# A change to a kernel

A Trainium2 kernel in Tile for eight cores. Each change is traced through the code before it is run; then its result is given, and at the end why.

## The inputs

From the reference program:

~~~python
D_MODEL = 1024
BATCH = 1
SEQ = 2048
DEPTH = 1
GLA_HEADS = 4
GLA_VAL_WIDTH = D_MODEL // 2
GLA_DV = GLA_VAL_WIDTH // GLA_HEADS
GLA_DK = GLA_DV // 2
GLA_KEY_WIDTH = GLA_HEADS * GLA_DK
GLA_GATE_RANK = 16
GLA_TAU = 16.0
GLA_CHUNK = 64
ATT_WIDTH = D_MODEL - GLA_VAL_WIDTH
ATT_HEAD_DIM = 64
ATT_HEADS = ATT_WIDTH // ATT_HEAD_DIM
ROT_DIM = ATT_HEAD_DIM // 4
ROPE_THETA = 500000.0
DILATED_PATTERNS = ((128, 1), (512, 4), (2048, 16))
MIX_WIDTH = GLA_VAL_WIDTH + ATT_WIDTH
IN_WIDTH = 2 * GLA_KEY_WIDTH + 2 * GLA_VAL_WIDTH + 2 * GLA_GATE_RANK + 3 * ATT_WIDTH
MOE_GROUPS = 4
MOE_EXPERTS_PER_GROUP = 8
MOE_N_EXPERTS = MOE_GROUPS * MOE_EXPERTS_PER_GROUP
MOE_TOP_K = 2
MOE_D_FF = D_MODEL // 2
MOE_BLOCK = 128
EPS = 1e-6
NEG_INF = -1e30
kernel_name = 'hybrid_gla_dilated_attn_hier_moe'
_drawn_inputs = setup_float32
def setup_float32(seed: int = 0) -> dict:
    key = jax.random.key(0)
    ks = jax.random.split(key, 18)
    def nrm(k, shape, scale):
        return jax.random.normal(k, shape, jnp.float32) * scale
    return {
        'x': nrm(ks[0], (BATCH, SEQ, D_MODEL), 1.0),
        'norm1_w': 1.0 + nrm(ks[1], (DEPTH, D_MODEL), 0.02),
        'w_in': nrm(ks[2], (DEPTH, D_MODEL, IN_WIDTH), D_MODEL ** -0.5),
        'gla_fwd_gate_w': nrm(ks[3], (DEPTH, GLA_GATE_RANK, GLA_KEY_WIDTH), GLA_GATE_RANK ** -0.5),
        'gla_fwd_gate_b': nrm(ks[4], (DEPTH, GLA_KEY_WIDTH), 0.1),
        'gla_bwd_gate_w': nrm(ks[5], (DEPTH, GLA_GATE_RANK, GLA_KEY_WIDTH), GLA_GATE_RANK ** -0.5),
        'gla_bwd_gate_b': nrm(ks[6], (DEPTH, GLA_KEY_WIDTH), 0.1),
        'gla_norm_w': 1.0 + nrm(ks[7], (DEPTH, GLA_DV), 0.02),
        'w_out': nrm(ks[8], (DEPTH, MIX_WIDTH, D_MODEL), MIX_WIDTH ** -0.5),
        'norm2_w': 1.0 + nrm(ks[9], (DEPTH, D_MODEL), 0.02),
        'router_group_w': nrm(ks[10], (DEPTH, D_MODEL, MOE_GROUPS), D_MODEL ** -0.5),
        'router_group_b': nrm(ks[11], (DEPTH, MOE_GROUPS), 0.01),
        'router_expert_w': nrm(ks[12], (DEPTH, MOE_GROUPS, D_MODEL, MOE_EXPERTS_PER_GROUP), D_MODEL ** -0.5),
        'router_expert_b': nrm(ks[13], (DEPTH, MOE_GROUPS, MOE_EXPERTS_PER_GROUP), 0.01),
        'expert_w_gate': nrm(ks[14], (DEPTH, MOE_N_EXPERTS, D_MODEL, MOE_D_FF), D_MODEL ** -0.5),
        'expert_w_up': nrm(ks[15], (DEPTH, MOE_N_EXPERTS, D_MODEL, MOE_D_FF), D_MODEL ** -0.5),
        'expert_w_down': nrm(ks[16], (DEPTH, MOE_N_EXPERTS, MOE_D_FF, D_MODEL), MOE_D_FF ** -0.5),
        'final_norm_w': 1.0 + nrm(ks[17], (D_MODEL,), 0.02),
    }
def setup_float32(seed=0):
    import zlib
    import numpy as np
    out = dict(_drawn_inputs(seed))
    spreads = {}
    factors = {'router_group_b': 4.781, 'router_expert_b': 3.526, 'final_norm_w': 2.877}
    for name, (base, spread) in spreads.items():
        noise = np.random.default_rng([zlib.crc32(name.encode()), seed]).standard_normal(out[name].shape)
        drawn = base * np.exp(spread * noise) if base else spread * noise
        out[name] = __import__('jax').numpy.asarray(drawn.astype(out[name].dtype))
    for name, factor in factors.items():
        out[name] = (out[name] * factor).astype(out[name].dtype)
    return out
def setup_inputs():
    return {k: jnp.asarray(v).astype(jnp.bfloat16) for k, v in setup_float32(0).items()}
~~~

## The kernel

This version passes the check below.

~~~python
from contextlib import ExitStack
import numpy as np
import concourse.bass as bass
from concourse import mybir
from concourse.libnrt import PhysicalAddress, get_dma_mask_from_physical, logical_to_physical_core_id
G = [list(range(8))]
AF = mybir.ActivationFunctionType
OP = mybir.AluOpType
AX = mybir.AxisListType
BF = mybir.dt.bfloat16
F32 = mybir.dt.float32
U32 = mybir.dt.uint32
I32 = mybir.dt.int32
SYNC = mybir.DependencyClass.Sync
DATA = mybir.DependencyReason.DATA
CAP = 100
CELL = 64
def input_shard_spec():
    ax = ("core_a", "core_b", "hbm")
    s = (None, ax, None, None)
    return {"x": (None, ax, None), "expert_w_gate": s, "expert_w_up": s, "expert_w_down": s}
def _bf16_consts():
    p = np.arange(128)[:, None]
    q = np.arange(128)[None, :]
    c = {}
    c["trif"] = (p <= q).astype(np.float32) - (p <= 63)
    c["trib"] = (p >= q).astype(np.float32) - (p >= 64)
    ex = np.zeros((128, 4))
    ex[:, 0] = (np.arange(128) <= 63)
    ex[:, 1] = (np.arange(128) > 63)
    ex[:, 2] = (np.arange(128) >= 64)
    ex[:, 3] = (np.arange(128) < 64)
    c["ex"] = ex
    c["maskf"] = (p <= q)
    c["maskb"] = (p >= q)
    w = np.arange(256)[None, :]
    c["band"] = ((w - p) >= 0) & ((w - p) <= 128)
    c["ustrict"] = (p < q)
    c["ones"] = np.ones((128, 128))
    c["iota"] = np.broadcast_to(np.arange(CAP)[None, :], (128, CAP))
    v = np.zeros((128, 8, 4, 4))
    v[:, :, :, 0] = np.arange(8)[None, :, None]
    v[:, :, :, 1] = np.arange(128)[:, None, None]
    v[:, :, :, 3] = 1.0
    c["vals0"] = v.reshape(128, -1)
    c["vals1"] = v.reshape(128, -1)
    return c
def _f32_consts():
    c = {}
    half = 8
    inv = 500000.0 ** (-(np.arange(0, 16, 2, dtype=np.float32) / 16.0))
    t = np.arange(16)[None, :, None] * 128 + np.arange(128)[:, None, None]
    ang = t.astype(np.float32) * inv[None, None, :].astype(np.float32)
    c["cos"] = np.cos(ang).reshape(128, -1)
    c["sin"] = np.sin(ang).reshape(128, -1)
    r = np.ones((128, 4, 8))
    r[:, :, 0] = 0
    c["reset"] = r.reshape(128, -1)
    c["eps"] = np.full((128, 1), 1e-6)
    c["iota8"] = np.broadcast_to(np.arange(8)[None, :], (128, 8))
    c["mhalf"] = np.full((128, 2), -0.5)
    c["mln8"] = np.full((128, 1), -np.log(8.0))
    return c
def _blob(nc, pool, consts, dt, name, eng, npdt):
    n = sum(v.shape[1] for v in consts.values())
    arr = np.concatenate([np.asarray(v, dtype=np.float32) for v in consts.values()], axis=1)
    dram = nc.inline_tensor(np.ascontiguousarray(arr.astype(npdt)), name=name + "_tab")
    t = pool.tile([128, n], dt, name=name)
    eng.dma_start(out=t[:], in_=dram[:, :])
    out, o = {}, 0
    for k, v in consts.items():
        out[k] = t[:, o:o + v.shape[1]]
        o += v.shape[1]
    return out
def kernel(tc, ins, outs):
    import ml_dtypes
    nc = tc.nc
    V, S, P, T, SP = nc.vector, nc.scalar, nc.gpsimd, nc.tensor, nc.sync
    st = ExitStack()
    per = st.enter_context(tc.sbuf_pool(name="per", bufs=1))
    dp = st.enter_context(tc.tile_pool(name="dram", bufs=1, space=bass.MemoryType.DRAM))
    pid = SP.partition_id()
    x = ins["x"][0]
    idt = nc.inline_tensor(np.eye(128).astype(ml_dtypes.bfloat16), name="ident_tab")
    ident = per.tile([128, 128], BF, name="ident")
    mh = per.tile([128, 8], F32, name="mh")
    P.memset(mh[:], -0.5)
    zr = per.tile([128, 512], BF, name="zr")
    V.memset(zr[:], 0.0)
    h_ = per.tile([128, 2, 1024], F32, name="h")
    MRa = per.tile([64, 8, 256], BF, name="MRa")
    wo = per.tile([128, 4, 1024], BF, name="wo")
    qs = ExitStack()
    Q = qs.enter_context(tc.sbuf_pool(name="q", bufs=1))
    MX = Q.tile([128, 2048], BF, name="MX")
    MRg_ = Q.tile([64, 8, 256], BF, name="MRg")
    MRg = MRg_[:]
    MG = Q.tile([128, 4, 256], BF, name="MG")
    wog = Q.tile([128, 4, 1024], BF, name="wog")
    gs = ExitStack()
    GP = gs.enter_context(tc.sbuf_pool(name="g", bufs=1))
    us = ExitStack()
    U = us.enter_context(tc.sbuf_pool(name="u", bufs=1))
    ps_stack = ExitStack()
    ps = ps_stack.enter_context(tc.psum_pool(name="ps", bufs=2))
    psx_ = ExitStack()
    psx = psx_.enter_context(tc.psum_pool(name="psx", bufs=3))
    def nosync(a, b):
        tc.add_manual_dep(a.ins, b.ins.name, mybir.DependencyInfo(mybir.DependencyClass.NoSync, DATA), reason="order")
    xo = Q.tile([128, 2, 1024], BF, name="xo")
    SP.dma_start(out=xo[:], in_=x.rearrange("(t p) d -> p t d", p=128))
    SP.dma_start(out=ident[:], in_=idt[:, :])
    n1 = per.tile([128, 8], BF, name="n1")
    SP.dma_start(out=n1[:], in_=ins["norm1_w"][0].rearrange("(p k) -> p k", k=8))
    for i in range(8):
        wu = ps.tile([128, 512], F32, name="wu", tag="mm")
        T.matmul(wu[:], lhsT=zr[:, 0:128], rhs=zr[:], start=True, stop=True)
    n1f = per.tile([128, 8], F32, name="n1f")
    V.tensor_copy(n1f[:], n1[:])
    ss = per.tile([128, 2], F32, name="ss")
    msg = U.tile([128, 2, 1026], BF, name="msg")
    uall = []
    for t in range(2):
        jk = U.tile([128, 1024], BF, name="junk")
        S.activation(jk[:], xo[:, t], AF.Square, accum_out=ss[:, t:t + 1])
        V.tensor_copy(msg[:, t, 1024:1025], ss[:, t:t + 1])
        V.tensor_tensor(msg[:, t, 1025:1026], ss[:, t:t + 1], msg[:, t, 1024:1025], op=OP.subtract)
        pt = psx.tile([128, 8, 128], BF, name="pt", tag="mx")
        xk = xo[:, t].rearrange("p (d k) -> p k d", k=8)
        for k in range(8):
            T.transpose(pt[:, k, :], xk[:, k, :], ident[:])
        V.tensor_tensor(msg[:, t, 0:1024].rearrange("p (k f) -> p k f", k=8), pt[:],
                        n1f[:].unsqueeze(2).to_broadcast([128, 8, 128]), op=OP.mult)
        ua = U.tile([128, 8, 1026], BF, name=f"uall{t}")
        uall.append(ua)
        with tc.collective(replica_groups=G, shared_outs=[ua[:]], sems=1) as cc:
            (rs,) = cc.sems
            inc = cc.remote_dma_broadcast_einops(ua[:], msg[:, t], remote_sem=rs, repeat="R p f -> S p R f")
            cc.wait_inc(rs, inc, acquire=[ua[:]])
    for i in range(24):
        wu = ps.tile([128, 512], F32, name="wu", tag="mm")
        T.matmul(wu[:], lhsT=zr[:, 0:128], rhs=zr[:], start=True, stop=True)
    rstd = per.tile([128, 2], F32, name="rstd")
    win = U.tile([128, 8, 416], BF, name="win")
    wv = ins["w_in"][0].rearrange("(p k) c -> p k c", k=8)
    hh = (pid // 2) * 64
    for dst, src, n in ((0, pid * 64 + 1568, 64), (64, pid * 64 + 2080, 64), (128, pid * 64 + 2592, 64),
                        (192, 1536, 32), (288, hh, 64), (352, hh + 256, 64), (224, pid * 64 + 512, 64)):
        sl = slice(src, src + n) if isinstance(src, int) else bass.ds(src, n)
        SP.dma_start(out=win[:, :, dst:dst + n], in_=wv[:, :, sl])
    cf = _blob(nc, per, _f32_consts(), F32, "cf", SP, np.float32)
    GW = per.tile([128, 128], BF, name="GW")
    P.memset(GW[:], 0.0)
    SP.dma_start(out=GW[64:80, 0:64], in_=ins["gla_fwd_gate_w"][0][:, bass.ds(hh, 64)])
    SP.dma_start(out=GW[80:96, 64:128], in_=ins["gla_bwd_gate_w"][0][:, bass.ds(hh, 64)])
    SP.dma_start(out=GW[96:97, 0:64], in_=ins["gla_fwd_gate_b"][:, bass.ds(hh, 64)])
    SP.dma_start(out=GW[96:97, 64:128], in_=ins["gla_bwd_gate_b"][:, bass.ds(hh, 64)])
    cb = _blob(nc, per, _bf16_consts(), BF, "cb", SP, ml_dtypes.bfloat16)
    cb["ident"] = ident[:]
    wg = U.tile([128, 8, 512], BF, name="wgate")
    SP.dma_start(out=wg[:], in_=wv[:, :, 1024:1536])
    gnw = per.tile([128, 1], BF, name="gnw")
    SP.dma_start(out=gnw[:], in_=ins["gla_norm_w"][0].rearrange("(p o) -> p o", o=1))
    ebt = nc.inline_tensor(np.arange(32, dtype=np.float32).reshape(8, 4), name="ebase_tab")
    ebase = per.tile([128, 4], F32, name="ebase")
    SP.dma_start(out=ebase[:], in_=ebt[bass.ds(pid, 1), :].to_broadcast([128, 4]))
    rw = per.tile([128, 8, 36], BF, name="rw")
    rwe = per.tile([128, 4, 8, 8], BF, name="rwe")
    rwg = per.tile([128, 8, 4], BF, name="rwg")
    SP.dma_start(out=rwe[:], in_=ins["router_expert_w"][0].rearrange("g (p k) e -> p g k e", k=8))
    SP.dma_start(out=rwg[:], in_=ins["router_group_w"][0].rearrange("(p k) g -> p k g", k=8))
    rb = per.tile([128, 36], BF, name="rb")
    SP.dma_start(out=rb[:, 0:4], in_=ins["router_group_b"][:, :].to_broadcast([128, 4]))
    SP.dma_start(out=rb[:, 4:36], in_=ins["router_expert_b"][:, :, :].rearrange("a g e -> a (g e)").to_broadcast([128, 32]))
    n2 = per.tile([128, 1024], BF, name="n2")
    SP.dma_start(out=n2[:], in_=ins["norm2_w"][:, :].to_broadcast([128, 1024]))
    fw = per.tile([128, 1024], BF, name="fw")
    SP.dma_start(out=fw[:], in_=ins["final_norm_w"][:].unsqueeze(0).to_broadcast([128, 1024]))
    RSv = per.tile([128, 2, 8], F32, name="RSv")
    stg = [dp.tile([8 * CELL, 1024], BF, name=f"stg{t}") for t in range(2)]
    dv = dp.tile([2048, 64], BF, name="dv")
    N = Q.tile([128, 16, 416], BF, name="N")
    QA = Q.tile([64, 2, 2048], BF, name="QA")
    QV = Q.tile([128, 2048], BF, name="QV")
    QG = Q.tile([128, 2, 2048], BF, name="QG")
    P.memset(QV[96:128, :], 0.0)
    P.memset(QV[96:97, :], 1.0)
    zt = U.tile([128, 1024], BF, name="zt")
    P.memset(zt[:], 0.0)
    VP = [GP.tile([128, 16, 128], BF, name=f"VP{i}") for i in range(3)]
    for i in range(3):
        P.memset(VP[i][:, :, 0:64], 1.0)
    cosv = cf["cos"].rearrange("p (t f) -> p t f", f=8)
    sinv = cf["sin"].rearrange("p (t f) -> p t f", f=8)
    eb = GP.tile([128, 2048], BF, name="eb")
    ei = GP.tile([128, 2048], BF, name="ei")
    AF_ = [GP.tile([128, 16, 128], BF, name=f"a{d}") for d in range(2)]
    em = GP.tile([128, 16, 2], F32, name="em")
    KV = GP.tile([128, 64, 16], F32, name="KV")
    sgw = Q.tile([64, 8, 256], BF, name="sgw")
    def tiles(g):
        n0 = 8 * (g % 2) + g // 2
        return slice(n0, n0 + 7, 2)
    def rtiles(g):
        n0 = 9 - 8 * (g % 2) - g // 2
        return slice(n0, n0 + 7, 2)
    def stage_a(g):
        t, r0 = g // 2, 4 * (g % 2)
        if r0 == 0:
            V.tensor_tensor(RSv[:, t], uall[t][:, :, 1024], uall[t][:, :, 1025], op=OP.add)
            V.tensor_scalar(RSv[:, t], RSv[:, t], 1.0 / 1024, 1e-6, op0=OP.mult, op1=OP.add)
            P.tensor_tensor(out=RSv[:, t], in0=RSv[:, t], in1=mh[:], op=OP.pow)
        for r in range(r0, r0 + 4):
            tt = 2 * r + t
            pn = psx.tile([128, 416], F32, name="pn", tag="mx")
            for k in range(8):
                T.matmul(pn[:], lhsT=uall[t][:, r, 128 * k:128 * k + 128], rhs=win[:, k, :], start=(k == 0), stop=(k == 7))
            if r % 2:
                S.activation(N[:, tt, :], pn[:], AF.Copy, scale=RSv[:, t, r:r + 1])
            else:
                V.tensor_scalar_mul(N[:, tt, :], pn[:], RSv[:, t, r:r + 1])
    def stage_b(g):
        tl = tiles(g)
        tn = list(range(16))[tl]
        qv = QV[:].rearrange("p (t f) -> p t f", t=16)
        qg = QG[:].rearrange("p i (t f) -> p i t f", t=16)
        qa = QA[:].rearrange("p i (t f) -> p i t f", t=16)
        SP.dma_start(out=dv[:].rearrange("(t p) d -> p t d", p=128)[:, tl], in_=N[:, tl, 128:192])
        qk = N[:, tl, 0:128].rearrange("p t (b c) -> p t b c", b=2)
        a1, a2 = qk[:, :, :, 0:8], qk[:, :, :, 8:16]
        cs = cosv[:, tl].unsqueeze(2).to_broadcast([128, 4, 2, 8])
        sn = sinv[:, tl].unsqueeze(2).to_broadcast([128, 4, 2, 8])
        rr = [Q.tile([128, 4, 2, 8], F32, name=f"r{i}") for i in range(4)]
        V.tensor_tensor(rr[0][:], a1, cs, op=OP.mult)
        V.tensor_tensor(rr[1][:], a2, sn, op=OP.mult)
        V.tensor_tensor(rr[2][:], a2, cs, op=OP.mult)
        V.tensor_tensor(rr[3][:], a1, sn, op=OP.mult)
        V.tensor_tensor(a1, rr[0][:], rr[1][:], op=OP.subtract)
        V.tensor_tensor(a2, rr[2][:], rr[3][:], op=OP.add)
        nd = Q.tile([128, 4, 2, 2, 64], BF, name="nd")
        for i in range(2):
            P.tensor_copy(out=nd[:, :, i], in_=N[:, tl, 288 + 64 * i:352 + 64 * i].unsqueeze(2).to_broadcast([128, 4, 2, 64]))
        pv = ps.tile([128, 4, 128], BF, name="pv", tag="at")
        for j in range(4):
            T.transpose(pv[:, j, :], N[:, tn[j], 128:256], ident[:])
        S.copy(qv[0:96, tl], pv[0:96])
        pg = ps.tile([128, 2, 4, 128], BF, name="pg2", tag="at")
        for i in range(2):
            for j in range(4):
                T.transpose(pg[:, i, j, :], nd[:, j, i].rearrange("p a b -> p (a b)"), ident[:])
        S.copy(qg[:, :, tl], pg[:])
        pa = ps.tile([64, 2, 4, 128], BF, name="pa2", tag="at")
        for i in range(2):
            for j in range(4):
                T.transpose(pa[:, i, j, :], N[:, tn[j], 64 * i:64 * i + 64], ident[:])
        V.tensor_copy(qa[:, :, tl], pa[:])
    def gates():
        V.tensor_scalar(ss[:], ss[:], 1.0 / 1024, 1e-6, op0=OP.mult, op1=OP.add)
        P.tensor_tensor(out=rstd[:], in0=ss[:], in1=mh[:, 0:2], op=OP.pow)
        gn = U.tile([128, 2, 512], BF, name="gn")
        for t in range(2):
            pg = psx.tile([128, 512], F32, name="pg", tag="mx")
            for k in range(8):
                T.matmul(pg[:], lhsT=msg[:, t, 128 * k:128 * k + 128], rhs=wg[:, k, :], start=(k == 0), stop=(k == 7))
            a = S.activation(gn[:, t], pg[:], AF.Silu, scale=rstd[:, t:t + 1])
        pre = S.preload_act_table_set("natural_log_exp_and_others")
        nosync(pre, a)
        gnf = per.tile([128, 1], F32, name="gnf")
        V.tensor_copy(gnf[:], gnw[:])
        pt = psx.tile([128, 4, 2, 128], BF, name="pt", tag="mx")
        for t in range(2):
            for h in range(4):
                T.transpose(pt[:, h, t, :], gn[:, t, 128 * h:128 * h + 128], ident[:])
        sgv = sgw[:].rearrange("p (h i) f -> p h i f", i=2)
        for i in range(2):
            hs = slice(64 * i, 64 * i + 64)
            V.tensor_scalar_mul(sgv[:, :, i, :], pt[hs].rearrange("p h t f -> p h (t f)"), gnf[hs])
        return pre
    def act(*a, **k):
        nosync(S.activation(*a, **k), pre)
    def stage_c(g):
        tl, rv = tiles(g), rtiles(g)
        tn = list(range(16))[tl]
        ebv, eiv = (a[:].rearrange("p (t f) -> p t f", t=16)[:, tl] for a in (eb, ei))
        qg = QG[:].rearrange("p i (t f) -> p i t f", t=16)
        pz = ps.tile([128, 4, 128], F32, name="pz", tag="mm")
        for j in range(4):
            n = tn[j]
            T.matmul(pz[:, j, :], lhsT=QV[64:128, 128 * n:128 * n + 128], rhs=GW[64:128, :], start=True, stop=True)
        az = U.tile([128, 4, 128], F32, name="az", bufs=2)
        la = U.tile([128, 4, 128], BF, name="la", bufs=2)
        act(az[:], pz[:], AF.Abs)
        act(az[:], az[:], AF.Exp, scale=-1.0)
        act(az[:], az[:], AF.Ln, bias=1.0)
        V.scalar_tensor_tensor(la[:], pz[:], 0.0, az[:], op0=OP.min, op1=OP.subtract)
        pe = ps.tile([128, 4, 2], F32, name="pe", tag="mm")
        pb = ps.tile([128, 4, 128], F32, name="pb", tag="mm")
        for j in range(4):
            T.matmul(pe[0:64, j, :], lhsT=la[:, j, 0:64], rhs=cb["ex"][:, 0:2], start=True, stop=True)
            T.matmul(pe[64:128, 3 - j, :], lhsT=la[:, j, 64:128], rhs=cb["ex"][:, 2:4], start=True, stop=True)
        for j in range(4):
            T.matmul(pb[0:64, j, :], lhsT=la[:, j, 0:64], rhs=cb["trif"], start=True, stop=True)
            T.matmul(pb[64:128, j, :], lhsT=la[:, j, 64:128], rhs=cb["trib"], start=True, stop=True)
        act(eiv, pb[:], AF.Exp, scale=-1.0 / 16)
        V.tensor_tensor(eiv, eiv, qg[:, 1, tl], op=OP.mult)
        act(em[0:64, tl, :], pe[0:64], AF.Exp, scale=1.0 / 16)
        act(em[64:128, rv, :], pe[64:128], AF.Exp, scale=1.0 / 16)
        act(ebv, pb[:], AF.Exp, scale=1.0 / 16, bias=cf["mln8"])
        V.tensor_tensor(ebv, ebv, qg[:, 0, tl], op=OP.mult)
        for d, mk in ((0, "maskf"), (1, "maskb")):
            pa = psx.tile([128, 4, 128], F32, name="pa", bufs=1)
            for j in range(4):
                nl = slice(128 * tn[j], 128 * tn[j] + 128)
                T.matmul(pa[:, j, :], lhsT=ei[64 * d:64 * d + 64, nl], rhs=eb[64 * d:64 * d + 64, nl],
                         start=True, stop=True)
            V.tensor_tensor(AF_[d][:, tl], pa[:], cb[mk].unsqueeze(1).to_broadcast([128, 4, 128]), op=OP.mult)
        kiT = U.tile([128, 4, 128], BF, name="kiT", bufs=2)
        pk = ps.tile([128, 4, 128], BF, name="pk", tag="mm")
        for j in range(4):
            n = tn[j]
            T.transpose(pk[:, j, :], ei[:, 128 * n:128 * n + 128], ident[:])
        S.copy(kiT[:], pk[:])
        pkv = ps.tile([128, 4, 64], F32, name="pkv", tag="mm")
        for j in range(4):
            n = tn[j]
            T.matmul(pkv[0:64, j, :], lhsT=kiT[:, j, 0:64], rhs=N[:, n, 224:288], start=True, stop=True)
            T.matmul(pkv[64:128, 3 - j, :], lhsT=kiT[:, j, 64:128], rhs=N[:, n, 224:288], start=True, stop=True)
        for h0, s_ in ((0, tl), (64, rv)):
            hs = slice(h0, h0 + 64)
            V.tensor_tensor(KV[hs, :, s_], pkv[hs].rearrange("p j v -> p v j"),
                            em[hs, s_, 1].unsqueeze(1).to_broadcast([64, 64, 4]), op=OP.mult)
    def vclass():
        SP.dma_start(out=VP[2][:, :, 64:128], in_=dv[:].rearrange("(p c) d -> p c d", c=16))
        for c in range(4):
            d = SP.dma_start(out=VP[1][:, 4 * c:4 * c + 4, 64:128],
                             in_=dv[:].rearrange("(b p c) d -> c p b d", b=4, c=4)[c])
        return d
    stage_a(0)
    pre = gates()
    stage_a(1)
    stage_b(0)
    stage_c(0)
    stage_a(2)
    stage_b(1)
    stage_c(1)
    stage_a(3)
    stage_b(2)
    stage_c(2)
    stage_b(3)
    vlast = vclass()
    P.tensor_copy(out=VP[0][:, :, 64:128], in_=N[:, :, 128:192])
    stage_c(3)
    chunks = [vlast, vlast]
    def held(out, in_):
        d = SP.dma_start(out=out, in_=in_)
        tc.add_manual_dep(d.ins, chunks[-2].ins.name, mybir.DependencyInfo(SYNC, DATA), reason="throttle")
        chunks.append(d)
    for t in range(2):
        for i in range(4):
            held(stg[t][128 * i:128 * i + 128, :], zt[:])
    held(wog[:], ins["w_out"][0, 0:512].rearrange("(c p) d -> p c d", p=128))
    held(wo[:], ins["w_out"][0, 512:1024].rearrange("(c p) d -> p c d", p=128))
    P.tensor_copy(out=rw[:, :, 0:4], in_=rwg[:])
    for g in range(4):
        P.tensor_copy(out=rw[:, :, 4 + 8 * g:12 + 8 * g], in_=rwe[:, g])
    us.close()
    psx_.close()
    ws_ = ExitStack()
    WP = ws_.enter_context(tc.sbuf_pool(name="w", bufs=1, side="right", reuse_waits="tile"))
    eg = WP.tile([128, 4, 8, 512], BF, name="eg")
    eu = WP.tile([128, 4, 8, 512], BF, name="eu")
    for e in range(4):
        held(eg[:, e], ins["expert_w_gate"][0, e].rearrange("(p k) f -> p k f", k=8))
        held(eu[:, e], ins["expert_w_up"][0, e].rearrange("(p k) f -> p k f", k=8))
    el = GP.tile([128, 16], F32, name="el")
    V.tensor_tensor(el[:], em[:, :, 0], em[:, :, 1], op=OP.mult)
    V.memset(el[:, 0:1], 0.0)
    SC = KV
    ELB = GP.tile([128, 64, 16], F32, name="ELB", tag="t4")
    S.copy(ELB[:], el[:].unsqueeze(1).to_broadcast([128, 64, 16]))
    V.tensor_tensor_scan(SC[:].rearrange("p a b -> p (a b)"), ELB[:].rearrange("p a b -> p (a b)"),
                         KV[:].rearrange("p a b -> p (a b)"), 0.0, op0=OP.mult, op1=OP.add)
    SM = GP.tile([128, 16, 64], BF, name="SM")
    P.memset(SM[0:64, 0, :], 0.0)
    P.memset(SM[64:128, 15, :], 0.0)
    V.tensor_tensor(SM[0:64, 1:16, :], SC[0:64, :, 0:15].rearrange("p v n -> p n v"),
                    em[0:64, 1:16, 0:1].to_broadcast([64, 15, 64]), op=OP.mult)
    V.tensor_tensor(SM[64:128, 14::-1, :], SC[64:128, :, 0:15].rearrange("p v n -> p n v"),
                    em[64:128, 1:16, 0:1].to_broadcast([64, 15, 64]), op=OP.mult)
    for b in range(4):
        po = ps.tile([64, 4, 128], F32, name="po", tag="mm")
        for j in range(4):
            n = 4 * b + j
            nl = slice(128 * n, 128 * n + 128)
            T.matmul(po[:, j, :], lhsT=N[:, n, 224:288], rhs=AF_[0][:, n, :], start=True, stop=False)
            T.matmul(po[:, j, :], lhsT=N[:, n, 224:288], rhs=AF_[1][:, n, :], start=False, stop=False)
            T.matmul(po[:, j, :], lhsT=SM[:, n, :], rhs=eb[:, nl], start=False, stop=True)
        S.copy(MX[0:64, 512 * b:512 * b + 512], po[:].rearrange("p j f -> p (j f)"))
    with tc.collective(replica_groups=G, shared_outs=[MRg], sems=1) as cc:
        (rs,) = cc.sems
        inc = cc.remote_dma_broadcast_einops(MRg, MX[0:64], remote_sem=rs, rearrange="R p (S f) -> S p R f")
        cc.wait_inc(rs, inc, acquire=[MRg])
    os_ = ExitStack()
    pso = os_.enter_context(tc.psum_pool(name="pso", bufs=1))
    OT = [pso.tile([128, 512], F32, name=f"OT{b}") for b in range(4)]
    for b in range(4):
        T.matmul(OT[b][:], lhsT=zr[:, 0:128], rhs=zr[:], start=True, stop=False, skip_group_check=True)
    KT, QT = QA[:, 1, :], QA[:, 0, :]
    near, mid, far = [], [], []
    for j in range(16):
        lo, hi = max(0, 128 * j - 64), min(2048, 128 * j + 192)
        segs, s = [], lo
        while s < hi:
            e_ = min(hi, (s // 512 + 1) * 512)
            segs.append((s - lo, e_ - s, s // 512, s % 512, 1))
            s = e_
        near.append((KT[:, 128 * j:128 * j + 128], QT[:, lo:hi], hi - lo, lo - (128 * j - 64), VP[0][:, j, :], segs))
    for c in range(4):
        for b in range(4):
            lo, hi = max(0, 128 * b - 64), min(512, 128 * b + 192)
            segs, s = [], lo
            while s < hi:
                e_ = min(hi, (s // 128 + 1) * 128)
                segs.append((s - lo, e_ - s, s // 128, 4 * (s % 128) + c, 4))
                s = e_
            k0 = 512 * b + c
            mid.append((KT[:, k0:k0 + 509:4], QT[:, 4 * lo + c:4 * (hi - 1) + c + 1:4], hi - lo,
                        lo - (128 * b - 64), VP[1][:, 4 * c + b, :], segs))
    for c in range(16):
        segs = [(32 * b, 32, b, c, 16) for b in range(4)]
        far.append((KT[:, c:c + 2033:16], QT[:, c:c + 2033:16], 128, 64, VP[2][:, c, :], segs))
    groups = ([far[i:i + 4] for i in range(0, 16, 4)] + [mid[i:i + 2] for i in range(0, 16, 2)]
              + [near[i:i + 2] for i in range(0, 16, 2)])
    left = [sum(1 for grp in groups for b_ in grp for s in b_[5] if s[2] == b) for b in range(4)]
    for gi, grp in enumerate(groups):
        tot = sum(b_[2] for b_ in grp)
        pS = ps.tile([128, 512], F32, name="pS", tag="at")
        o = 0
        for (k_, q_, n_, m_, v_, segs) in grp:
            T.matmul(pS[:, o:o + n_], lhsT=k_, rhs=q_, start=True, stop=True)
            o += n_
        pt = GP.tile([128, 512], BF, name="pP", bufs=3)
        act(pt[:, 0:tot], pS[:, 0:tot], AF.Exp, scale=0.125)
        if all(b_[2] == 256 for b_ in grp):
            V.tensor_tensor(pt[:].rearrange("p (a f) -> p a f", a=2), pt[:].rearrange("p (a f) -> p a f", a=2),
                            cb["band"].unsqueeze(1).to_broadcast([128, 2, 256]), op=OP.mult)
        elif len(grp) == 4:
            V.tensor_tensor(pt[:].rearrange("p (a f) -> p a f", a=4), pt[:].rearrange("p (a f) -> p a f", a=4),
                            cb["band"][:, 64:192].unsqueeze(1).to_broadcast([128, 4, 128]), op=OP.mult)
        else:
            o = 0
            for (k_, q_, n_, m_, v_, segs) in grp:
                V.tensor_tensor(pt[:, o:o + n_], pt[:, o:o + n_], cb["band"][:, m_:m_ + n_], op=OP.mult)
                o += n_
        o = 0
        for (k_, q_, n_, m_, v_, segs) in grp:
            for (s0, sn_, bk, c0, stp) in segs:
                left[bk] -= 1
                T.matmul(OT[bk][:, c0:c0 + stp * (sn_ - 1) + 1:stp], lhsT=v_, rhs=pt[:, o + s0:o + s0 + sn_],
                         start=False, stop=(left[bk] == 0), skip_group_check=True)
            o += n_
    for b in range(4):
        rc = GP.tile([128, 512], F32, name="rc", bufs=2)
        act(rc[64:128], OT[b][0:64, :], AF.Ln)
        act(rc[64:128], rc[64:128], AF.Exp, scale=-1.0)
        V.tensor_tensor(MX[64:128, 512 * b:512 * b + 512], OT[b][64:128, :], rc[64:128], op=OP.mult)
    sq = GP.tile([64, 8, 256], BF, name="sq", tag="t4")
    V.tensor_tensor(sq[:], MRg, MRg, op=OP.mult)
    V.tensor_tensor(MRg, MRg, sgw[:], op=OP.mult)
    mrv = MRg.rearrange("p (h i) f -> p h i f", i=2)
    for hp in range(2):
        hs = slice(2 * hp, 2 * hp + 2)
        pq = ps.tile([64, 2, 256], F32, name="pq", tag="mm")
        for i in range(2):
            h = 2 * hp + i
            T.matmul(pq[:, i, :], lhsT=cb["ones"][0:64, 0:64], rhs=sq[:, 2 * h, :], start=True, stop=False)
            T.matmul(pq[:, i, :], lhsT=cb["ones"][0:64, 0:64], rhs=sq[:, 2 * h + 1, :], start=False, stop=True)
        gr = GP.tile([64, 2, 256], F32, name="gr")
        V.tensor_scalar(gr[:], pq[:], 1.0 / 128, 1e-6, op0=OP.mult, op1=OP.add)
        act(gr[:], gr[:], AF.Ln)
        grb = GP.tile([64, 2, 256], BF, name="grb")
        act(grb[:], gr[:], AF.Exp, scale=-0.5)
        for i in range(2):
            V.tensor_tensor(MG[64 * i:64 * i + 64, hs], mrv[:, hs, i, :], grb[:], op=OP.mult)
    for t in range(2):
        for c in range(2):
            py = ps.tile([128, 512], F32, name="py", tag="mm")
            for k in range(4):
                T.matmul(py[:], lhsT=MG[:, k, 128 * t:128 * t + 128], rhs=wog[:, k, 512 * c:512 * c + 512],
                         start=(k == 0), stop=(k == 3))
            V.tensor_tensor(h_[:, t, 512 * c:512 * c + 512], py[:], xo[:, t, 512 * c:512 * c + 512], op=OP.add)
    os_.close()
    ps_stack.close()
    with tc.collective(replica_groups=G, shared_outs=[MRa[:]], sems=1) as cc:
        (rs,) = cc.sems
        inc = cc.remote_dma_broadcast_einops(MRa[:], MX[64:128], remote_sem=rs, rearrange="R p (S f) -> S p R f")
        cc.wait_inc(rs, inc, acquire=[MRa[:]])
    gs.close()
    qs.close()
    ps_stack = ExitStack()
    ps = ps_stack.enter_context(tc.psum_pool(name="psn", bufs=4))
    ms_ = ExitStack()
    M = ms_.enter_context(tc.sbuf_pool(name="m", bufs=1, reuse_waits="tile"))
    ps2_ = ms_.enter_context(tc.psum_pool(name="ps2", bufs=2))
    MA = M.tile([128, 4, 256], BF, name="MA")
    u2 = M.tile([128, 2, 1024], BF, name="u2")
    junk = M.tile([128, 1024], BF, name="junk2")
    ed = M.tile([128, 4, 4, 1024], BF, name="ed")
    lg = M.tile([128, 2, 36], F32, name="lg")
    wt = M.tile([128, 2, 2], F32, name="wt")
    ro = M.tile([128, 2, 2], U32, name="ro")
    eid = M.tile([128, 2, 2], F32, name="eid")
    gix = M.tile([128, 2, 4], U32, name="gix")
    six = M.tile([128, 2, 4], U32, name="six")
    RT = [M.tile([128, 8, 2], BF, name=f"RT{t}") for t in range(2)]
    z2 = M.tile([128, 128], BF, name="z2")
    V.memset(z2[:], 0.0)
    u2d = dp.tile([2048, 1024], BF, name="u2d")
    u2v = u2d[:].rearrange("(t r p) d -> t p r d", r=8, t=2)
    rcv = [dp.tile([8 * CELL, 1024], BF, name=f"rcv{t}") for t in range(2)]
    fin0 = dp.tile([8, 128, 1024], BF, name="fin0")
    fin1 = [dp.tile([8, 128, 512], BF, name=f"fin1{c}") for c in range(2)]
    mrv = MRa[:].rearrange("p (h i) f -> p h i f", i=2)
    V.tensor_copy(MA[0:64], mrv[:, :, 0, :])
    V.tensor_copy(MA[64:128], mrv[:, :, 1, :])
    def rnorm(t):
        S.activation(junk[:], h_[:, t], AF.Square, accum_out=ss[:, t:t + 1])
        S.activation(ss[:, t:t + 1], ss[:, t:t + 1], AF.Ln, scale=1.0 / 1024, bias=cf["eps"])
        S.activation(rstd[:, t:t + 1], ss[:, t:t + 1], AF.Exp, scale=-0.5)
    def project(t):
        for c in range(2):
            cl = slice(512 * c, 512 * c + 512)
            py = ps.tile([128, 512], F32, name="py", tag="mm")
            for k in range(4):
                T.matmul(py[:], lhsT=MA[:, k, 128 * t:128 * t + 128], rhs=wo[:, k, cl], start=(k == 0), stop=(k == 3))
            V.tensor_tensor(h_[:, t, cl], py[:], h_[:, t, cl], op=OP.add)
        rnorm(t)
        V.scalar_tensor_tensor(u2[:, t], h_[:, t], rstd[:, t:t + 1], n2[:], op0=OP.mult, op1=OP.mult)
    def share(t):
        with tc.collective(replica_groups=G, shared_outs=[u2v[t]], sems=1) as cc:
            (rs,) = cc.sems
            inc = cc.remote_dma_broadcast_einops(u2v[t], u2[:, t], remote_sem=rs, repeat="R p d -> S p R d")
            cc.wait_inc(rs, inc, acquire=[u2v[t]])
    def route(t, R):
        pt = ps.tile([128, 8, 128], BF, name="pt", tag="mm")
        uk = u2[:, t].rearrange("p (d k) -> p k d", k=8)
        for k in range(8):
            T.transpose(pt[:, k, :], uk[:, k, :], cb["ident"])
        u2T = R.tile([128, 8, 128], BF, name="u2T")
        V.tensor_copy(u2T[:], pt[:])
        pl = ps.tile([128, 36], F32, name="pl", tag="mm")
        for k in range(8):
            T.matmul(pl[:], lhsT=u2T[:, k, :], rhs=rw[:, k, :], start=(k == 0), stop=(k == 7))
        V.tensor_tensor(lg[:, t, :], pl[:], rb[:], op=OP.add)
        glp = R.tile([128, 8], F32, name="glp")
        V.memset(glp[:], -1e30)
        V.tensor_copy(glp[:, 0:4], lg[:, t, 0:4])
        gm = R.tile([128, 8], F32, name="gm")
        gi = R.tile([128, 8], U32, name="gi")
        V.max(out=gm[:], in_=glp[:])
        V.max_index(out=gi[:], in_max=gm[:], in_values=glp[:])
        gf = R.tile([128, 1], F32, name="gf")
        V.tensor_copy(gf[:], gi[:, 0:1])
        ohg = R.tile([128, 4], F32, name="ohg")
        V.tensor_scalar(ohg[:], cf["iota8"][:, 0:4], gf[:], None, op0=OP.is_equal)
        tm = R.tile([128, 4, 8], F32, name="tm")
        V.tensor_tensor(tm[:], lg[:, t, 4:36].rearrange("p (g e) -> p g e", g=4),
                        ohg[:].unsqueeze(2).to_broadcast([128, 4, 8]), op=OP.mult)
        es = R.tile([128, 8], F32, name="es")
        V.tensor_reduce(es[:], tm[:].rearrange("p g e -> p e g"), axis=AX.X, op=OP.add)
        emx = R.tile([128, 8], F32, name="emx")
        eix = R.tile([128, 8], U32, name="eix")
        V.max(out=emx[:], in_=es[:])
        V.max_index(out=eix[:], in_max=emx[:], in_values=es[:])
        e2 = R.tile([128, 2], F32, name="e2")
        V.tensor_copy(e2[:], eix[:, 0:2])
        V.scalar_tensor_tensor(eid[:, t], gf[:].to_broadcast([128, 2]), 8.0, e2[:], op0=OP.mult, op1=OP.add)
        rp = R.tile([128, 2], BF, name="rp")
        V.tensor_copy(rp[:], eid[:, t])
        with tc.collective(replica_groups=G, shared_outs=[RT[t][:]], sems=1) as cc:
            (rs,) = cc.sems
            inc = cc.remote_dma_broadcast_einops(RT[t][:], rp[:], remote_sem=rs, repeat="R p f -> S p R f")
            cc.wait_inc(rs, inc, acquire=[RT[t][:]])
        return gm, emx
    def lists(t, R):
        m2 = R.tile([128, 4, 8, 2], BF, name="m2")
        for e in range(4):
            V.tensor_scalar(m2[:, e], RT[t][:], ebase[:, e:e + 1], None, op0=OP.is_equal)
        mm = R.tile([128, 4, 8], BF, name="mm_")
        V.tensor_tensor(mm[:], m2[:, :, :, 0], m2[:, :, :, 1], op=OP.add)
        mf = mm[:].rearrange("p e r -> p (e r)")
        inc_ = R.tile([128, 32], F32, name="inc_")
        V.tensor_tensor_scan(inc_[:], cf["reset"], mf, 0.0, op0=OP.mult, op1=OP.add)
        exc = R.tile([128, 32], BF, name="exc")
        V.tensor_tensor(exc[:], inc_[:], mf, op=OP.subtract)
        pp = ps.tile([128, 32], F32, name="pp", tag="mm")
        T.matmul(pp[:], lhsT=cb["ustrict"], rhs=mf, start=True, stop=False)
        T.matmul(pp[:], lhsT=cb["ones"], rhs=exc[:], start=False, stop=True)
        posm = R.tile([128, 4, 8], F32, name="posm")
        V.scalar_tensor_tensor(posm[:].rearrange("p e r -> p (e r)"), pp[:], 1.0, mf, op0=OP.add, op1=OP.mult)
        V.tensor_scalar(posm[:], posm[:], -1.0, None, op0=OP.add)
        mt = R.tile([128, 8], BF, name="mt")
        pex = R.tile([128, 4, 8], F32, name="pex")
        V.memset(pex[:, 0], 0.0)
        V.tensor_copy(pex[:, 1], mm[:, 0])
        V.tensor_tensor(pex[:, 2], pex[:, 1], mm[:, 1], op=OP.add)
        V.tensor_tensor(pex[:, 3], pex[:, 2], mm[:, 2], op=OP.add)
        V.tensor_tensor(mt[:], pex[:, 3], mm[:, 3], op=OP.add)
        pj = ps.tile([128, 8], F32, name="pj", tag="mm")
        T.matmul(pj[:], lhsT=cb["ustrict"], rhs=mt[:], start=True, stop=True)
        V.tensor_tensor(pex[:], pex[:], pj[:].unsqueeze(1).to_broadcast([128, 4, 8]), op=OP.add)
        big = R.tile([128, 4, 8], F32, name="big")
        V.tensor_scalar(big[:], pex[:], float(CELL), 4096.0, op0=OP.is_ge, op1=OP.mult)
        vals = cb[f"vals{t}"].rearrange("p (r e v) -> p r e v", e=4, v=4)
        V.tensor_tensor(vals[:, :, :, 2].rearrange("p r e -> p e r"), pex[:], big[:], op=OP.add)
        OH = R.tile([128, 8, 4, CAP], BF, name="OH")
        for r in range(8):
            for e in range(4):
                V.tensor_scalar(OH[:, r, e], cb["iota"], posm[:, e, r:r + 1], None, op0=OP.is_equal)
        pi_ = ps.tile([128, 4, 4], F32, name="pi", tag="mm")
        T.matmul(pi_[:].rearrange("p a b -> p (a b)"), lhsT=z2[:], rhs=z2[:, 0:16], start=True, stop=False,
                 skip_group_check=True)
        for r in range(8):
            for e in range(4):
                T.matmul(pi_[0:CAP, e, :], lhsT=OH[:, r, e, :], rhs=vals[:, r, e, :],
                         start=False, stop=(r == 7), skip_group_check=True)
        xv = R.tile([128, 4, 4], F32, name="xv")
        t1 = R.tile([128, 4], F32, name="t1")
        V.tensor_copy(xv[:], pi_[:])
        V.scalar_tensor_tensor(t1[:], xv[:, :, 0], 128.0, xv[:, :, 1], op0=OP.mult, op1=OP.add)
        V.tensor_scalar(gix[:, t], t1[:], 1024.0 * t, None, op0=OP.add)
        t3 = R.tile([128, 4], F32, name="t3")
        V.scalar_tensor_tensor(t3[:], xv[:, :, 0], float(CELL), xv[:, :, 2], op0=OP.mult, op1=OP.add)
        t2 = R.tile([128, 4], F32, name="t2")
        V.tensor_scalar(t2[:], xv[:, :, 3], -4096.0, 4096.0, op0=OP.mult, op1=OP.add)
        V.tensor_tensor(t3[:], t3[:], t2[:], op=OP.add)
        V.tensor_copy(six[:, t], t3[:])
    def weights(t, R, gm, emx):
        ge = R.tile([128, 4], F32, name="ge")
        V.tensor_scalar(ge[:], lg[:, t, 0:4], gm[:, 0:1], None, op0=OP.subtract)
        Z = R.tile([128, 1], F32, name="Z")
        S.activation(ge[:], ge[:], AF.Exp, accum_out=Z[:])
        ex = R.tile([128, 1], F32, name="ex")
        V.tensor_tensor(ex[:], emx[:, 1:2], emx[:, 0:1], op=OP.subtract)
        xe = S.activation(ex[:], ex[:], AF.Exp)
        V.scalar_tensor_tensor(Z[:], ex[:], 1.0, Z[:], op0=OP.add, op1=OP.mult)
        V.reciprocal(wt[:, t, 0:1], Z[:])
        V.tensor_tensor(wt[:, t, 1:2], wt[:, t, 0:1], ex[:], op=OP.mult)
        ci = R.tile([128, 2], I32, name="ci")
        V.tensor_copy(ci[:], eid[:, t])
        V.tensor_single_scalar(ci[:], ci[:], 2, op=OP.arith_shift_right)
        cr = R.tile([128, 2], F32, name="cr")
        V.tensor_copy(cr[:], ci[:])
        coh = R.tile([128, 2, 8], F32, name="coh")
        V.tensor_tensor(coh[:], cf["iota8"].unsqueeze(1).to_broadcast([128, 2, 8]),
                        cr[:].unsqueeze(2).to_broadcast([128, 2, 8]), op=OP.is_equal)
        cnt = R.tile([128, 8], BF, name="cnt")
        V.tensor_tensor(cnt[:], coh[:, 0], coh[:, 1], op=OP.add)
        pc = ps.tile([128, 8], F32, name="pc", tag="mm")
        T.matmul(pc[:], lhsT=cb["ustrict"], rhs=cnt[:], start=True, stop=True)
        V.tensor_tensor(coh[:], coh[:], pc[:].unsqueeze(1).to_broadcast([128, 2, 8]), op=OP.mult)
        jo = R.tile([128, 2], F32, name="jo")
        V.tensor_reduce(jo[:], coh[:], axis=AX.X, op=OP.add)
        sm_ = R.tile([128, 1], F32, name="sm")
        V.tensor_tensor(sm_[:], cr[:, 0:1], cr[:, 1:2], op=OP.is_equal)
        lt = R.tile([128, 2], F32, name="lt")
        V.tensor_tensor(lt[:, 0:1], eid[:, t, 1:2], eid[:, t, 0:1], op=OP.is_lt)
        V.tensor_tensor(lt[:, 1:2], eid[:, t, 0:1], eid[:, t, 1:2], op=OP.is_lt)
        V.scalar_tensor_tensor(jo[:], lt[:], sm_[:], jo[:], op0=OP.mult, op1=OP.add)
        V.scalar_tensor_tensor(jo[:], cr[:], float(CELL), jo[:], op0=OP.mult, op1=OP.add)
        V.tensor_scalar_min(jo[:], jo[:], float(8 * CELL - 1))
        V.tensor_copy(ro[:, t], jo[:])
        return xe
    rs_ = ExitStack()
    R = rs_.enter_context(tc.sbuf_pool(name="r", bufs=2, reuse_waits="tile"))
    E = rs_.enter_context(tc.sbuf_pool(name="e", bufs=1, reuse_waits="tile"))
    xg = {}
    def fetch(t, e):
        xg[t, e] = E.tile([128, 1024], BF, name="xg", bufs=6)
        P.indirect_dma_start(out=xg[t, e][0:CAP, :], out_offset=None, in_=u2d[:],
                             in_offset=bass.IndirectOffsetOnAxis(ap=gix[0:CAP, t, e:e + 1], axis=0))
    def ffn(t, e):
        xk = xg[t, e][0:CAP].rearrange("p (d k) -> p k d", k=8)
        pt = ps.tile([128, 8, 128], BF, name="pt", tag="mm")
        for k in range(8):
            T.transpose(pt[:, k, 0:CAP], xk[:, k, :], cb["ident"][0:CAP, 0:CAP])
        xT = E.tile([128, 8, CAP], BF, name="xT", bufs=2)
        V.tensor_copy(xT[:], pt[:, :, 0:CAP])
        hT = E.tile([128, 4, CAP], BF, name="hT", bufs=2)
        pgt = ps2_.tile([128, 4, CAP], F32, name="pgt")
        put = ps2_.tile([128, 4, CAP], F32, name="put")
        for W_, pd in ((eg, pgt), (eu, put)):
            for f in range(4):
                for k in range(8):
                    T.matmul(pd[:, f, :], lhsT=W_[:, e, k, 128 * f:128 * f + 128], rhs=xT[:, k, :],
                             start=(k == 0), stop=(k == 7))
        sl_ = E.tile([128, 4, CAP], F32, name="sl", bufs=2)
        nosync(S.activation(sl_[:], pgt[:], AF.Silu), xe)
        V.tensor_tensor(hT[:], put[:], sl_[:], op=OP.mult)
        yb = E.tile([128, 1024], BF, name="yb", bufs=3)
        for c in range(2):
            pd = ps.tile([128, 512], F32, name="pd", tag="mm")
            for f in range(4):
                T.matmul(pd[0:CAP, :], lhsT=hT[:, f, :], rhs=ed[:, e, f, 512 * c:512 * c + 512],
                         start=(f == 0), stop=(f == 3))
            S.copy(yb[0:CAP, 512 * c:512 * c + 512], pd[0:CAP, :])
        P.indirect_dma_start(out=stg[t][:], out_offset=bass.IndirectOffsetOnAxis(ap=six[0:CAP, t, e:e + 1], axis=0),
                             in_=yb[0:CAP, :], in_offset=None, bounds_check=8 * CELL - 1, oob_is_err=False)
    yg = E.tile([128, 2, 2, 1024], BF, name="yg")
    fo = E.tile([128, 2, 1024], BF, name="fo")
    def back(t):
        with tc.collective(replica_groups=G, shared_outs=[rcv[t][:]], sems=1) as cc:
            (rs,) = cc.sems
            inc = cc.remote_dma_broadcast_einops(rcv[t][:].flatten(), stg[t][:].flatten(), remote_sem=rs,
                                                 rearrange="R (S c) -> S (R c)")
            cc.wait_inc(rs, inc, acquire=[rcv[t][:]])
        for a in range(2):
            P.indirect_dma_start(out=yg[:, t, a, :], out_offset=None, in_=rcv[t][:],
                                 in_offset=bass.IndirectOffsetOnAxis(ap=ro[:, t, a:a + 1], axis=0))
    def combine(t):
        for a in range(2):
            V.scalar_tensor_tensor(h_[:, t], yg[:, t, a, :], wt[:, t, a:a + 1], h_[:, t], op0=OP.mult, op1=OP.add)
        S.activation(junk[:], h_[:, t], AF.Square, accum_out=ss[:, t:t + 1])
        V.tensor_scalar(ss[:, t:t + 1], ss[:, t:t + 1], 1.0 / 1024, 1e-6, op0=OP.mult, op1=OP.add)
        P.tensor_tensor(out=rstd[:, t:t + 1], in0=ss[:, t:t + 1], in1=mh[:, 0:1], op=OP.pow)
        for c in range(2):
            cl = slice(512 * c, 512 * c + 512)
            V.scalar_tensor_tensor(fo[:, t, cl], h_[:, t, cl], rstd[:, t:t + 1], fw[:, cl], op0=OP.mult, op1=OP.mult)
    dst = outs[0][0].rearrange("(r t p) d -> t r p d", r=8, t=2)
    for e in range(4):
        held(ed[:, e], ins["expert_w_down"][0, e].rearrange("(k p) d -> p k d", p=128))
    project(0)
    share(0)
    g0 = route(0, R)
    project(1)
    share(1)
    g1 = route(1, R)
    lists(0, R)
    for e in range(4):
        fetch(0, e)
    weights(0, R, *g0)
    xe = weights(1, R, *g1)
    lists(1, R)
    fetch(1, 0)
    for e in range(4):
        ffn(0, e)
        if e < 3:
            fetch(1, e + 1)
    back(0)
    ffn(1, 0)
    ffn(1, 1)
    combine(0)
    with tc.collective(replica_groups=G, shared_outs=[fin0[:]], sems=1) as cc:
        (rs,) = cc.sems
        inc = cc.remote_dma_broadcast_einops(fin0[:].rearrange("r p d -> p r d"), fo[:, 0], remote_sem=rs,
                                             repeat="R p d -> S p R d")
        cc.wait_inc(rs, inc, acquire=[fin0[:]])
    SP.dma_start(out=dst[0], in_=fin0[:])
    ffn(1, 2)
    ffn(1, 3)
    back(1)
    combine(1)
    with tc.collective(replica_groups=G, shared_outs=[fin1[0][:], fin1[1][:]], sems=2) as cc:
        for arm in tc.SwitchCoreId([mybir.EngineType.Pool, mybir.EngineType.SP], n=512):
            rank = arm.logical % 8
            first = arm.logical - rank
            phys = [logical_to_physical_core_id(first + r, arm.node_id_4, trn_type="TRN2") for r in range(8)]
            to = PhysicalAddress.from_phys(phys[0])
            for c in range(2):
                cc.remote_dma(fin1[c][rank], fo[:, 1, 512 * c:512 * c + 512], remote_sem=cc.sems[c], pid=to.pnc,
                              routing_id=arm.pa.rid,
                              dma_engine_mask=get_dma_mask_from_physical(phys[rank], phys[0]))
            if rank == 0:
                got = sum(bin(get_dma_mask_from_physical(p, phys[0])).count("1") for p in phys)
                for c in range(2):
                    cc.wait_inc(cc.sems[c], got, acquire=[fin1[c][:]])
                    SP.dma_start(out=dst[1][:, :, 512 * c:512 * c + 512], in_=fin1[c][:])
    rs_.close()
    ws_.close()
    ms_.close()
    ps_stack.close()
    st.close()
~~~

## The check

Each version is built for the chip and then run in the instruction-level simulator with its race detector on. The run must end, and the outputs must be finite and agree with the reference within bounds. A version can fail by a data race, a semaphore race, a deadlock, NaN or inf, wrong values, a read of memory that it has not written, or a refusal by the build. The simulator fills memory that was never written with NaN and refuses most reads of bytes that still belong to an earlier tile. Tile gives a tile its slot at its first write; tiles of one tag take their slots in the order in which the code first writes them, while other ready work may be reordered; a deadlock over slots is found when the kernel is built.

## Change 1, to the kernel above

~~~diff
--- before.py
+++ after.py
@@ -431,8 +431,36 @@
         far.append((KT[:, c:c + 2033:16], QT[:, c:c + 2033:16], 128, 64, VP[2][:, c, :], segs))
     groups = ([far[i:i + 4] for i in range(0, 16, 4)] + [mid[i:i + 2] for i in range(0, 16, 2)]
               + [near[i:i + 2] for i in range(0, 16, 2)])
+    def gate():
+        sq = GP.tile([64, 8, 256], BF, name="sq", tag="t4")
+        V.tensor_tensor(sq[:], MRg, MRg, op=OP.mult)
+        V.tensor_tensor(MRg, MRg, sgw[:], op=OP.mult)
+        mrv = MRg.rearrange("p (h i) f -> p h i f", i=2)
+        for hp in range(2):
+            hs = slice(2 * hp, 2 * hp + 2)
+            pq = ps.tile([64, 2, 256], F32, name="pq", tag="mm")
+            for i in range(2):
+                h = 2 * hp + i
+                T.matmul(pq[:, i, :], lhsT=cb["ones"][0:64, 0:64], rhs=sq[:, 2 * h, :], start=True, stop=False)
+                T.matmul(pq[:, i, :], lhsT=cb["ones"][0:64, 0:64], rhs=sq[:, 2 * h + 1, :], start=False, stop=True)
+            gr = GP.tile([64, 2, 256], F32, name="gr")
+            V.tensor_scalar(gr[:], pq[:], 1.0 / 128, 1e-6, op0=OP.mult, op1=OP.add)
+            act(gr[:], gr[:], AF.Ln)
+            grb = GP.tile([64, 2, 256], BF, name="grb")
+            act(grb[:], gr[:], AF.Exp, scale=-0.5)
+            for i in range(2):
+                V.tensor_tensor(MG[64 * i:64 * i + 64, hs], mrv[:, hs, i, :], grb[:], op=OP.mult)
+        for t in range(2):
+            for c in range(2):
+                py = ps.tile([128, 512], F32, name="py", tag="mm")
+                for k in range(4):
+                    T.matmul(py[:], lhsT=MG[:, k, 128 * t:128 * t + 128], rhs=wog[:, k, 512 * c:512 * c + 512],
+                             start=(k == 0), stop=(k == 3))
+                V.tensor_tensor(h_[:, t, 512 * c:512 * c + 512], py[:], xo[:, t, 512 * c:512 * c + 512], op=OP.add)
     left = [sum(1 for grp in groups for b_ in grp for s in b_[5] if s[2] == b) for b in range(4)]
     for gi, grp in enumerate(groups):
+        if gi == 12:
+            gate()
         tot = sum(b_[2] for b_ in grp)
         pS = ps.tile([128, 512], F32, name="pS", tag="at")
         o = 0
@@ -464,31 +492,6 @@
         act(rc[64:128], OT[b][0:64, :], AF.Ln)
         act(rc[64:128], rc[64:128], AF.Exp, scale=-1.0)
         V.tensor_tensor(MX[64:128, 512 * b:512 * b + 512], OT[b][64:128, :], rc[64:128], op=OP.mult)
-    sq = GP.tile([64, 8, 256], BF, name="sq", tag="t4")
-    V.tensor_tensor(sq[:], MRg, MRg, op=OP.mult)
-    V.tensor_tensor(MRg, MRg, sgw[:], op=OP.mult)
-    mrv = MRg.rearrange("p (h i) f -> p h i f", i=2)
-    for hp in range(2):
-        hs = slice(2 * hp, 2 * hp + 2)
-        pq = ps.tile([64, 2, 256], F32, name="pq", tag="mm")
-        for i in range(2):
-            h = 2 * hp + i
-            T.matmul(pq[:, i, :], lhsT=cb["ones"][0:64, 0:64], rhs=sq[:, 2 * h, :], start=True, stop=False)
-            T.matmul(pq[:, i, :], lhsT=cb["ones"][0:64, 0:64], rhs=sq[:, 2 * h + 1, :], start=False, stop=True)
-        gr = GP.tile([64, 2, 256], F32, name="gr")
-        V.tensor_scalar(gr[:], pq[:], 1.0 / 128, 1e-6, op0=OP.mult, op1=OP.add)
-        act(gr[:], gr[:], AF.Ln)
-        grb = GP.tile([64, 2, 256], BF, name="grb")
-        act(grb[:], gr[:], AF.Exp, scale=-0.5)
-        for i in range(2):
-            V.tensor_tensor(MG[64 * i:64 * i + 64, hs], mrv[:, hs, i, :], grb[:], op=OP.mult)
-    for t in range(2):
-        for c in range(2):
-            py = ps.tile([128, 512], F32, name="py", tag="mm")
-            for k in range(4):
-                T.matmul(py[:], lhsT=MG[:, k, 128 * t:128 * t + 128], rhs=wog[:, k, 512 * c:512 * c + 512],
-                         start=(k == 0), stop=(k == 3))
-            V.tensor_tensor(h_[:, t, 512 * c:512 * c + 512], py[:], xo[:, t, 512 * c:512 * c + 512], op=OP.add)
     os_.close()
     ps_stack.close()
     with tc.collective(replica_groups=G, shared_outs=[MRa[:]], sems=1) as cc:
@@ -520,6 +523,9 @@
     rcv = [dp.tile([8 * CELL, 1024], BF, name=f"rcv{t}") for t in range(2)]
     fin0 = dp.tile([8, 128, 1024], BF, name="fin0")
     fin1 = [dp.tile([8, 128, 512], BF, name=f"fin1{c}") for c in range(2)]
+    for i in range(8):
+        wu = ps2_.tile([128, 4, CAP], F32, name="pgt")
+        T.matmul(wu[:].rearrange("p a b -> p (a b)"), lhsT=z2[:], rhs=MX[:, 2048 - 4 * CAP:2048], start=True, stop=True)
     mrv = MRa[:].rearrange("p (h i) f -> p h i f", i=2)
     V.tensor_copy(MA[0:64], mrv[:, :, 0, :])
     V.tensor_copy(MA[64:128], mrv[:, :, 1, :])
@@ -540,7 +546,7 @@
         with tc.collective(replica_groups=G, shared_outs=[u2v[t]], sems=1) as cc:
             (rs,) = cc.sems
             inc = cc.remote_dma_broadcast_einops(u2v[t], u2[:, t], remote_sem=rs, repeat="R p d -> S p R d")
-            cc.wait_inc(rs, inc, acquire=[u2v[t]])
+            return cc.wait_inc(rs, inc, acquire=[u2v[t]])
     def route(t, R):
         pt = ps.tile([128, 8, 128], BF, name="pt", tag="mm")
         uk = u2[:, t].rearrange("p (d k) -> p k d", k=8)
@@ -614,9 +620,10 @@
         vals = cb[f"vals{t}"].rearrange("p (r e v) -> p r e v", e=4, v=4)
         V.tensor_tensor(vals[:, :, :, 2].rearrange("p r e -> p e r"), pex[:], big[:], op=OP.add)
         OH = R.tile([128, 8, 4, CAP], BF, name="OH")
-        for r in range(8):
-            for e in range(4):
-                V.tensor_scalar(OH[:, r, e], cb["iota"], posm[:, e, r:r + 1], None, op0=OP.is_equal)
+        for r in range(0, 8, 2):
+            V.tensor_tensor(OH[:, r:r + 2], cb["iota"].unsqueeze(1).unsqueeze(1).to_broadcast([128, 2, 4, CAP]),
+                            posm[:, :, r:r + 2].rearrange("p e r -> p r e").unsqueeze(3).to_broadcast([128, 2, 4, CAP]),
+                            op=OP.is_equal)
         pi_ = ps.tile([128, 4, 4], F32, name="pi", tag="mm")
         T.matmul(pi_[:].rearrange("p a b -> p (a b)"), lhsT=z2[:], rhs=z2[:, 0:16], start=True, stop=False,
                  skip_group_check=True)
@@ -727,14 +734,20 @@
             cl = slice(512 * c, 512 * c + 512)
             V.scalar_tensor_tensor(fo[:, t, cl], h_[:, t, cl], rstd[:, t:t + 1], fw[:, cl], op0=OP.mult, op1=OP.mult)
     dst = outs[0][0].rearrange("(r t p) d -> t r p d", r=8, t=2)
-    for e in range(4):
-        held(ed[:, e], ins["expert_w_down"][0, e].rearrange("(k p) d -> p k d", p=128))
     project(0)
-    share(0)
+    w0 = share(0)
     g0 = route(0, R)
     project(1)
-    share(1)
+    w1 = share(1)
     g1 = route(1, R)
+    for i in range(20):
+        wu = ps2_.tile([128, 4, CAP], F32, name="pgt")
+        T.matmul(wu[:].rearrange("p a b -> p (a b)"), lhsT=z2[:], rhs=u2[:, 1, 0:4 * CAP], start=True, stop=True)
+    chunks += [w0, w0]
+    for e in range(4):
+        if e == 2:
+            chunks += [w1, w1]
+        held(ed[:, e], ins["expert_w_down"][0, e].rearrange("(k p) d -> p k d", p=128))
     lists(0, R)
     for e in range(4):
         fetch(0, e)
~~~

### Trace

1. Hunks in order.
- `gate()`: the `sq`/`MRg`/`pq`/`gr`/`MG`/`py` block moves from after the attention loop to `gi == 12`. Tags: `t4`, `gr` and `grb` in GP, `mm` in PSUM.
- Eight matmuls into tag `pgt` of `ps2_`, reading `z2` and `MX[:, 1648:2048]`.
- `share` returns the value of `cc.wait_inc`.
- `OH` is built by four `tensor_tensor` instructions instead of 32 `tensor_scalar`.
- The `ed` loads move behind `route(1, R)` and are throttled on `w0`/`w1`. Twenty matmuls into `pgt` read `u2[:, 1, 0:400]`.

2. Does `gate()` read anything not yet written at `gi == 12`? `MRg` is received by the collective before the loop, with `acquire=[MRg]`. `sgw` comes from `gates()`, `wog` from a `held` load, and `xo` from the first DMA. The `sq` tile shares tag `t4` with `ELB`, whose only reader is the scan that forms `SC`, printed before `po`. Both tiles keep their first-write order.

3. PSUM during the loop: `ps` has tags `mm` and `at` with two slots each. `OT0..3` take four banks, for eight in all. `gate` first uses `mm` for two `pq` tiles, then four `py` tiles. Each is evacuated by VectorE in the same trip, so the third takes the slot of the first after `V.tensor_scalar(gr[:], pq[:] ...)`. The loop's `pS` uses `at`, and the open `OT` groups sit in other banks, so a `start=True` on `pq` clears no `OT` bits. The Trainium skill's PSUM page confines that clearing to the output's bank and quadrants.

4. Can the earlier position hang? VectorE may stand at `sq` until all eight cores' `MX[0:64]` arrive. Every core sends before its loop, so no send needs a later group. TensorE waits for `sq` at `pq`, and VectorE does not need a later matmul to write it. `MX[64:128]` is written afterwards from `OT`, as before. No cycle.

5. The new `MX` read: `qs.close()` has run, and `MX` was a tile of `Q`. Do the bytes still hold `MX`? The eight matmuls come before `V.tensor_copy(MA[0:64], ...)` in program order, and no code between them and the close writes an M tile except `V.memset(z2[:], 0.0)`. A release depends on all accessors of its tile, so the late matmuls count among the accessors that `MX` must outlive. A tile that takes those bytes later then waits for them.

6. Could `z2` need `MX`'s bytes, closing a cycle (`z2` write waits for the release, the release for the matmul, the matmul for `z2`)? `MX` is the first Q tile, 4096 bytes a partition. If M starts where Q did and lays tags out as declared, `MA` has bytes 0 to 2048 and `u2` 2048 to 6144. These overlap `MX` and are written after the warm-ups. Before `z2` lie 2048 + 4096 + 2048 + 32768 bytes plus some small tiles, about 41.5 KB. That falls in Q's `QA` (35840 to 44032), long finished. So there is no cycle in that layout. The printed lines do not show the allocator's actual order, nor whether a tile may be named after its pool closes; this stays a residual risk.

7. Values and shape of that matmul: lhsT `[128,128]`, rhs `[128,400]`, out `[128,400]` fp32, 1600 bytes, inside one bank. `MX` rows 0:64 are written for all four `b` from `po`, and rows 64:128 for all four `b` from `OT`, so nothing is unwritten. The result is never read; the initial `wu` tiles behave likewise. Its reads beside the `MRa` send are read against read.

8. Slots of `pgt`: two. The eight matmuls, twenty matmuls, then the `ffn` tiles go in order, all shaped `[128, 4, CAP]`. An unread `wu` is freed after its matmul, and the same engine writes the next. `psn` holds four banks and `ps2` two tags of two, so eight. The first `ffn` matmul has `start=True`, so stale warm-up sums are not added.

9. The twenty matmuls read `u2[:, 1, 0:400]`, written in `project(1)` by `scalar_tensor_tensor` over the whole row. `z2` was written earlier and is still live in M.

10. `OH`: output `OH[:, r:r+2]` is `[128,2,4,100]`. The iota view is `[128,1,1,100]` broadcast to that. `posm[:, :, r:r+2]` turns from `p e r` into `p r e`, then gains a unit axis. The element at (r, e, c) compares c with `posm[e, r]`, as before. First trip r=0 covers 0 and 1, a middle trip r=2 covers 2 and 3, the last r=6 covers 6 and 7. Three free dimensions also occur in `rr`'s `[128,4,2,8]` operands. Values 0 to 99 are exact in bf16, and VectorE compares in fp32. Both inputs are in SBUF and start at partition 0. The one-hot is equal.

11. Throttle: `chunks += [w0, w0]`; at e=0 `chunks[-2]` is `w0`; after one append it is again `w0` at e=1. At e=2 `w1, w1` is appended, so e=2 and e=3 wait for `w1`. `held` uses `.ins.name`, so `wait_inc` must return an instruction handle. The body of `wait_inc` is left out.

12. Does holding `ed` on SP stall a peer? Both shares and both `RT` broadcasts are written before these loads, so these four sends do not depend on the loads. `ffn` reads `ed` after them through tracked dependencies. Removing the earlier loads leaves no reader of `ed` in between, and the sync edge to a wait adds no increment to any semaphore.

13. Weighing: the moved gate, one-hot and throttle close on their lines. The riskiest access is the read of `MX` after `qs.close()`. What closes it is that a release depends on all accessors, with `MA` and `u2` written only after the eight matmuls. A refusal of a released tile, or an unprinted layout putting `z2` on `MX`, would come next. No certain fault follows from the printed lines, so a pass is forecast with moderate confidence.

Verdict before the run: it passes the check (chance of passing: 57 in 100).

### Result

The version deadlocked.

~~~text
concourse.bass_interp.DeadlockException: Deadlock detected!
Core 0, ins I-1381, BassTilePoolBoundary (release boundary of pool q) from kernel.py::502 deadlocked waiting for instruction I-1426, InstMatmult from kernel.py::528 to complete in instruction I-1381
Core 0, ins I-1381, BassTilePoolBoundary (release boundary of pool q) from kernel.py::502 deadlocked waiting for instruction I-1412, InstMatmult from kernel.py::528 to complete in instruction I-1381
Core 0, ins I-1381, BassTilePoolBoundary (release boundary of pool q) from concourse/kernel
~~~

## Why change 1 failed

Another version passed the same check. Against the failing version:

~~~diff
--- before.py
+++ after.py
@@ -525,7 +525,7 @@
     fin1 = [dp.tile([8, 128, 512], BF, name=f"fin1{c}") for c in range(2)]
     for i in range(8):
         wu = ps2_.tile([128, 4, CAP], F32, name="pgt")
-        T.matmul(wu[:].rearrange("p a b -> p (a b)"), lhsT=z2[:], rhs=MX[:, 2048 - 4 * CAP:2048], start=True, stop=True)
+        T.matmul(wu[:].rearrange("p a b -> p (a b)"), lhsT=z2[:], rhs=zr[:, 0:4 * CAP], start=True, stop=True)
     mrv = MRa[:].rearrange("p (h i) f -> p h i f", i=2)
     V.tensor_copy(MA[0:64], mrv[:, :, 0, :])
     V.tensor_copy(MA[64:128], mrv[:, :, 1, :])
@@ -742,7 +742,7 @@
     g1 = route(1, R)
     for i in range(20):
         wu = ps2_.tile([128, 4, CAP], F32, name="pgt")
-        T.matmul(wu[:].rearrange("p a b -> p (a b)"), lhsT=z2[:], rhs=u2[:, 1, 0:4 * CAP], start=True, stop=True)
+        T.matmul(wu[:].rearrange("p a b -> p (a b)"), lhsT=z2[:], rhs=zr[:, 0:4 * CAP], start=True, stop=True)
     chunks += [w0, w0]
     for e in range(4):
         if e == 2:
~~~

The cause is a use of a tile after its pool closed. `MX` is allocated with `MX = Q.tile([128, 2048], BF, name="MX")`, and `qs.close()` stands before the added matmuls that read `rhs=MX[:, 2048 - 4 * CAP:2048]`.

The message names `BassTilePoolBoundary (release boundary of pool q)`, waiting for two `InstMatmult` of one source line, I-1426 and I-1412, to complete. Both ids are higher than the boundary's own, I-1381, so they come after it. By the hunk headers, line 502 is `qs.close()` and line 528 is the added `T.matmul` that reads `MX`, so they are two of the eight warm-up matmuls, which alone read a tile of pool q after its close.

The boundary must wait for every accessor of the pool's tiles. The printed message shows only that half. The return half is likely that the matmuls wait for the boundary, through `z2`, a tile of the SBUF pool `M` opened after the close, or through ordering after the boundary itself; the `pgt` slots lie in PSUM and take no bytes of pool q. The rule comes from the message together with Tile's release, which depends on all accessors.

The repair's hunk 1 reads `zr[:, 0:4 * CAP]` instead. `zr` belongs to `per`, which stays open to the end, so no accessor of pool q follows its close. That removes the cause. Hunk 2 swaps `u2`, a tile of the open pool `M`, and is not needed for this fault.

On a chip. The build stops while the instructions are being ordered, so no program exists and nothing reaches a chip.

The trace in hindsight. Step 5 met the place and closed it the wrong way: "the late matmuls count among the accessors that `MX` must outlive". That is the half of the deadlock that the message shows. The release of pool q stands at `qs.close()`, and it was assumed without checking that a release could be put off past these instructions written after it, which likely wait for it in turn. The order `qs.close()`, then `z2 = M.tile(...)`, then the `MX` read shows it.

Step 6 asked for a cycle, but only through byte overlap of `z2` with `MX`; the boundary reported covers the pool q, not one tile's bytes. Its sum "2048 + 4096 + 2048 + 32768", some 41 KB, could not rule out a wait on that boundary, so its "no cycle in that layout" did not hold. Step 13 then named the `MX` read as the riskiest access and counted the release rule as what closes it.

Step 11 let the `ed` loads wait on `w0` and `w1` and left open whether `wait_inc` gives a usable handle; the passing version, which keeps those lines, shows that the build takes it. The pass does not show that the loads are held until the counts arrive, since the outputs do not depend on it.

To carry over. When a change adds a read of a tile, find the pool that allocated it and check that its `close()` comes later in the code than the read; a release that waits for all accessors can deadlock on one written after it.
